# Three-block transformer forward pass with recurrent, dilated, sparse and gated linear attention

A Trainium2 kernel in Tile, and a series of changes to it. Each change is traced through the code, then its result is given.

`weight_plan` lists every weight chunk in the order of use. The host packs the chunks into units of at most 1024 columns, and `Weights` streams those units by DMA and splits them on ScalarE and VectorE into high and low F32R parts. `gemm` takes chunks strictly in that order and multiplies each by the split activations with three TensorE matmuls (`mm3`) into a PSUM tile from the eight `ps` slots, which an `evac` callback then reads. Attention and recurrence work runs as Python generators in `bg`, which `tick` steps between matmuls and `force` steps when a gemm needs an operand. Pools `p2`, `p4`, `small` and `ps` hand out the buffers by tag, and Tile generates the semaphores from the recorded reads and writes.

## The inputs

The reference program's inputs, by name, type and shape:

~~~text
x: float32 [1, 512, 1024]
norm_mix: float32 [2, 1024]
norm_ffn: float32 [2, 1024]
hgrn_w_in: float32 [1, 1024, 4096]
hgrn_lb_logits: float32 [3, 1024]
hgrn_out_norm: float32 [1, 128]
hgrn_w_out: float32 [1, 1024, 1024]
attn_w_qkv: float32 [1, 1024, 4608]
attn_w_out: float32 [1, 1536, 1024]
ffn_w_in: float32 [2, 1024, 5632]
ffn_w_down: float32 [2, 2816, 1024]
final_norm: float32 [1024]
norm_mix_2: float32 [1, 1024]
w_in_2: float32 [1, 1024, 4904]
cmp_pe_k_2: float32 [1, 32, 64]
cmp_pe_v_2: float32 [1, 32, 64]
cmp_k_w1_2: float32 [1, 2048, 128]
cmp_k_w2_2: float32 [1, 128, 64]
cmp_v_w1_2: float32 [1, 2048, 128]
cmp_v_w2_2: float32 [1, 128, 64]
gla_gate_w2_2: float32 [1, 16, 256]
gla_gate_b_2: float32 [1, 256]
gla_norm_2: float32 [1, 128]
w_up_nsa_2: float32 [1, 512, 1024]
w_up_gla_2: float32 [1, 512, 1024]
w_out_2: float32 [1, 1024, 1024]
norm_ffn_2: float32 [1, 1024]
w_ffn_gate_2: float32 [1, 1024, 2816]
w_ffn_up_2: float32 [1, 1024, 2816]
w_ffn_down_2: float32 [1, 2816, 1024]
norm_final_2: float32 [1024]
~~~

## The kernel

This version passes the check below. Parts that the changes do not touch are left out, as marked.

~~~python
from collections import deque
import numpy as np
import concourse.bass as bass
import concourse.tile as tile
from concourse import mybir
F32 = mybir.dt.float32
F32R = mybir.dt.float32r
U8 = mybir.dt.uint8
AF = mybir.ActivationFunctionType
ALU = mybir.AluOpType
AX = mybir.AxisListType
S = 512
D = 1024
KD = 8
FF = 22
FH = 11
NEG = -1e30
EPS = 1e-6
UNIT = 1024
VC = {}
_n = 0
for _name, _w in [
# ... lines 23 to 27 left out
NVEC = _n
CC = {}
_n = 0
for _name, _w in [
    ("ident", 128), ("lvl", 384), ("causal", 512), ("prev", 128), ("dil", 128), ("cadd", 128), ("cmul", 128), ("rsel", 4),
]:
    CC[_name] = (_n, _n + _w)
    _n += _w
NCONST = _n
GLA_O = 512 + 768 + 24
def nsa_rows():
    return np.concatenate([np.arange((e * 4 + j) * 64, (e * 4 + j) * 64 + 64) for j in range(4) for e in range(2)])
def weight_plan():
    plan = []
    def fm(name, ks, tiles, lead=1):
        out = []
        groups = [tiles[:lead]] + [[t] for t in tiles[lead:]]
        for grp in groups:
            for k in ks:
                for t in grp:
                    out.append((name, k, t))
        return out
    def cols(o, n=128):
        return np.arange(o, o + n)
    def ffn(name_in, name_down, name_up=None):
        out = []
        for half in range(2):
            tiles = []
            for i in range(FH):
                tiles.append(cols((half * FH + i) * 128))
                tiles.append(cols(FF * 128 + (half * FH + i) * 128))
            out += fm(name_in, range(KD), tiles, 2 if half == 0 else 1)
            out += fm(name_down, range(half * FH, half * FH + FH), [cols(m * 128) for m in range(8)], 2)
        return out
    c = []
    for p in range(4):
        if p % 2 == 0:
            c += [("hin", k, cols(2048 + p * 256, 512)) for k in range(KD)]
        c += fm("hin", range(KD), [cols(p * 256), cols(p * 256 + 128), cols(1024 + p * 256), cols(1024 + p * 256 + 128)])
    c += fm("hin", range(KD), [cols(3072 + h * 128) for h in range(8)])
    c += fm("hout", range(KD), [cols(m * 128) for m in range(8)], 4)
    plan.append(("hgrn", c))
    plan.append(("ffn0", ffn("fin0", "fdn0")))
    c = []
    for t in range(4):
        tiles = [cols(w * 1536 + (g * 4 + t) * 128) for g in range(3) for w in range(3)]
        c += fm("qkv", range(KD), tiles, 2 if t == 0 else 1)
    c += fm("aout", [4 * g + t for t in range(4) for g in (1, 2, 0)], [cols(m * 128) for m in range(8)], 4)
    plan.append(("attn", c))
    plan.append(("ffn1", ffn("fin1", "fdn1")))
    c = []
    o_kv = 512
    o_g = 512 + 768
    o_gq = o_g + 24
    o_gk = o_gq + 256
    o_gv = o_gk + 256
    o_lr = o_gv + 512
    o_rg = o_lr + 16
    o_mg = o_rg + 512
    tok = np.concatenate([cols(o_kv + 3 * 128), cols(o_kv + 5 * 128), cols(o_g, 24), cols(o_lr, 16), cols(o_gv, 512)])
    tiles = [cols(o_kv), cols(o_kv + 128)]
    for j in range(2):
        tiles += [cols(o_gk + j * 128), cols(o_gq + j * 128)]
    c += fm("win2", range(KD), tiles, 2)
    for half in range(2):
        c += [("win2", k, tok[half * 404:half * 404 + 404]) for k in range(KD)]
    qrows = nsa_rows()
    tiles = [cols(o_kv + 256), cols(o_kv + 512)]
    tiles += [qrows[j * 128:j * 128 + 128] for j in range(4)]
    tiles += [cols(o_rg + h * 128) for h in range(4)]
    tiles += [cols(o_mg + i * 1024 + m * 128) for m in range(8) for i in range(2)]
    c += fm("win2", range(KD), tiles)
    for name in ("upg", "upn"):
        c += fm(name, range(4), [cols(m * 128) for m in range(8)], 2)
    c += fm("wout2", range(KD), [cols(m * 128) for m in range(8)], 2)
    plan.append(("blk2", c))
    plan.append(("ffn2", ffn("fin2", "fdn2")))
    return plan
def plan_units(sec, chunks):
    units, cur, w = [], [], 0
    for i, ch in enumerate(chunks):
        n = len(ch[2])
        if w + n > UNIT or (sec == "hgrn" and w and i <= KD):
            units.append((cur, w))
            cur, w = [], 0
        cur.append(ch)
        w += n
    if cur:
        units.append((cur, w))
    return units
def key(x):
    t = getattr(x, "tensor", None)
    return (x[:].tensor if t is None else t).name
def is_ap(x):
    return hasattr(x, "rearrange")
class Clock:
    HOP = 0.4
    def __init__(self):
        self.free = {"pe": 0.0, "v": 0.0, "a": 0.0, "g": 0.0}
        self.written, self.read = {}, {}
    def ready(self, tiles):
        return max([0.0] + [self.written.get(key(t), (0.0, ""))[0] + self.HOP for t in tiles])
    def cost(self, eng, op, out, ins):
        n = 1
        for d in out.shape[1:]:
            n *= d
        if eng == "pe":
            if op == "transpose":
                return 0.107
            if ins[0].dtype == F32:
                return 2 * max(0.08, n * 0.000834)
            return n * 0.000417 if n >= 256 else max(0.08, n * 0.000834)
        if eng == "a":
            return 0.14 + n * 0.00083 if n > 16 else 0.1
# ... lines 142 to 146 left out
    def issue(self, eng, op, outs, ins):
        t = self.free[eng]
        def after(log, x):
            at, who = log.get(key(x), (0.0, eng))
            return at if who == eng else at + self.HOP
        for x in ins:
            t = max(t, after(self.written, x))
        for x in outs:
            t = max(t, after(self.written, x), after(self.read, x))
        t += self.cost(eng, op, outs[0], ins)
        self.free[eng] = t
# ... lines 158 to 160 left out
class Timed:
    def __init__(self, eng, name, clock):
        self.eng, self.name, self.clock = eng, name, clock
    def __getattr__(self, op):
        f = getattr(self.eng, op)
        def call(*args, **kw):
            r = f(*args, **kw)
            outs = [x for x in (kw.get("out"), kw.get("accum_out")) if x is not None]
            ins = [x for n, x in kw.items() if n not in ("out", "accum_out") and is_ap(x)]
            aps = [x for x in args if is_ap(x)]
            if kw.get("out") is None:
                outs.insert(0, aps.pop(0))
            self.clock.issue(self.name, op, outs, aps + ins)
            return r
        return call
class Weights:
    RAW, SPLIT = 3, 3
    def __init__(self, prog, ctx, aps):
        tc = prog.tc
        self.nc, self.v, self.a = tc.nc, prog.v, prog.a
        self.raw_p = ctx.enter_context(tc.tile_pool(name="w_raw", bufs=self.RAW))
        self.sp_p = ctx.enter_context(tc.tile_pool(name="w_split", bufs=self.SPLIT))
        self.units = []
        for sec, chunks in weight_plan():
            off = 0
            for cur, w in plan_units(sec, chunks):
                ap = aps[sec][off:off + 128 * w].rearrange("(p n) -> p n", p=128)
                self.units.append((ap, [len(c[2]) for c in cur], w))
                off += 128 * w
        self.n_dma = self.n_split = 0
        self.raw, self.split = {}, {}
        self.at, self.pos, self.idx = 0, 0, 0
        self.look = 1
    def ahead(self, i):
        while self.n_split < min(i + self.look, len(self.units)):
            u = self.n_split
            self.load(u + 1)
            w = self.units[u][2]
            raw = self.raw.pop(u)
            hi = self.sp_p.tile([128, UNIT], F32R, name="w_hi", tag="w_hi")
            lo = self.sp_p.tile([128, UNIT], F32R, name="w_lo", tag="w_lo")
            self.a.copy(hi[:, :w], raw[:, :w])
            self.v.tensor_sub(lo[:, :w], raw[:, :w], hi[:, :w].bitcast(F32))
            self.split[u] = (hi, lo)
            self.n_split += 1
        self.load(self.n_split + self.RAW - 1)
    def load(self, n):
        while self.n_dma < min(n, len(self.units)):
            u = self.n_dma
            ap, _, w = self.units[u]
            raw = self.raw_p.tile([128, UNIT], F32, name="w_raw", tag="w_raw")
            self.nc.sync.dma_start(raw[:, :w], ap)
            self.raw[u] = raw
            self.n_dma += 1
    def take(self, n):
        ap, widths, w = self.units[self.at]
        if self.idx == 0:
            self.split.pop(self.at - 1, None)
            self.ahead(self.at)
        assert widths[self.idx] == n, (self.at, self.idx, widths, n)
        hi, lo = self.split[self.at]
        r = hi[:, self.pos:self.pos + n], lo[:, self.pos:self.pos + n]
        self.idx += 1
        self.pos += n
        if self.idx == len(widths):
            self.at, self.idx, self.pos = self.at + 1, 0, 0
        return r
class Program:
    def __init__(self, tc, ctx, I, O, dbg=None):
# ... lines 230 to 235 left out
        PS = bass.MemoryType.PSUM
        self.const = ctx.enter_context(tc.tile_pool(name="const", bufs=1))
        self.p2 = ctx.enter_context(tc.tile_pool(name="p2", bufs=27))
        self.p4 = ctx.enter_context(tc.tile_pool(name="p4", bufs=26))
        self.small = ctx.enter_context(tc.tile_pool(name="small", bufs=24))
        self.ps_p = ctx.enter_context(tc.tile_pool(name="ps", bufs=8, space=PS))
        self.bg, self.hooks, self.evq = [], deque(), []
        self.after_norm = None
    def s2(self, name, shape=(128, 512), dt=F32):
        return self.p2.tile(list(shape), dt, name=name, tag="s2")
    def s4(self, name, shape=(128, 2, 512), dt=F32):
        return self.p4.tile(list(shape), dt, name=name, tag="s4")
    def pair(self, name):
        t = self.s4(name, dt=F32R)
        return t[:, 0], t[:, 1]
    def sm(self, name, shape=(128, 4)):
        return self.small.tile(list(shape), F32, name=name, tag="sm")
    def ps(self, shape=(128, 512)):
        return self.ps_p.tile(list(shape), F32, name="ps", tag="ps")
    def dbg(self, name, ap):
        if name in self.dbg_aps:
            self.nc.gpsimd.dma_start(self.dbg_aps[name], ap)
    def spawn(self, gen, needs=(), first=False):
        ent = [gen, self.clock.ready(needs)]
        self.bg.insert(0, ent) if first else self.bg.append(ent)
    def step(self, ent):
        try:
            ent[1] = self.clock.ready(next(ent[0]))
        except StopIteration:
            self.bg.remove(ent)
    def tick(self):
        now = self.clock.free["pe"]
        for ent in self.bg:
            if ent[1] <= now:
                return self.step(ent)
    def force(self):
        self.step(min(self.bg, key=lambda e: e[1]))
    def drain(self):
        while self.bg:
            self.force()
    def tile_end(self, evacs):
        self.evq += evacs
        if self.hooks:
            self.hooks.popleft()()
        if not self.hooks:
            for e in self.evq:
                e()
            self.evq = []
    def mm3(self, out, a, b, first, last):
        self.t.matmul(out, a[1], b[0], start=first, stop=False, skip_group_check=True)
        self.t.matmul(out, a[0], b[0], start=False, stop=False, skip_group_check=True)
        self.t.matmul(out, a[0], b[1], start=False, stop=last, skip_group_check=True)
    def mm(self, out, a, b, first=True, last=True):
        self.t.matmul(out, a, b, start=first, stop=last, skip_group_check=True)
    def tr(self, out, a):
        self.t.transpose(out, a, self.ident)
    def gemm(self, xs, M, evac, lead=1, ms=None):
        K = len(xs)
        groups = [list(range(lead))] + [[m] for m in range(lead, M)]
        for grp in groups:
            accs = {m: self.ps() for m in grp}
            for k in range(K):
                if callable(xs[k]):
                    xs[k] = xs[k]()
                for m in grp:
                    self.mm3(accs[m], self.W.take(128), xs[k], k == 0, k == K - 1)
                    if k == K - 1 and m == grp[-1]:
                        self.tile_end([lambda m=m, ps=accs[m]: evac(m, ps) for m in grp])
                    self.tick()
    def norm_begin(self, gain, pre=None, operands=True):
        self.n_gain, self.n_pre, self.n_ops, self.n_last = gain, pre, operands, None
        self.u = [None] * KD
        self.n_acc = [None, None]
    def norm_feed(self, k):
        x = self.x[k]
        if not self.n_ops and k == KD - 1:
            self.n_last = self.s2("sq")
            self.a.activation(self.n_last, x, AF.Square)
            self.a.activation(x, x, AF.Copy, scale=self.n_gain[:, k:k + 1])
            return
        if self.n_ops:
            gn = self.n_gain[:, k:k + 1]
            hi, lo = self.pair("u")
            self.a.activation(hi, x, AF.Copy, scale=gn)
            self.v.scalar_tensor_tensor(lo, x, gn, hi.bitcast(F32), op0=ALU.mult, op1=ALU.subtract)
            self.u[k] = (hi, lo)
        scales = [1.0] if self.n_pre is None else [1.0, self.n_pre[:, k:k + 1]]
        for i, sc in enumerate(scales):
            if self.n_acc[i] is None:
                self.n_acc[i] = self.s2("sq_acc")
                self.a.activation(self.n_acc[i], x, AF.Square, scale=sc)
            else:
                sq = self.s2("sq")
# ... lines 329 to 353 left out
    def rsqrt_small(self, src):
        rt, r = self.sm("rt"), self.sm("r")
        self.a.activation(rt, src, AF.Sqrt, scale=1.0 / D, bias=self.eps)
        self.v.reciprocal(r, rt)
        return r
    def bcast(self, col, ps=None):
        ps = self.ps() if ps is None else ps
        for b in range(4):
            self.tr(ps[:, 128 * b:128 * b + 128], col[:, b:b + 1].to_broadcast([128, 128]))
        return ps
    def norm_bc(self):
        self.r_bc = self.s2("r_bc")
        self.v.tensor_copy(self.r_bc, self.bcast(self.r_tok))
        if self.after_norm:
            self.after_norm()
            self.after_norm = None
    def split(self, src, name):
        hi, lo = self.pair(name)
        self.a.copy(hi, src)
        self.v.tensor_sub(lo, src, hi.bitcast(F32))
        return hi, lo
    def load_x(self):
        self.x = []
        for k in range(KD):
            x = self.s2("x")
            self.nc.scalar.dma_start(x, self.I["xt"][k])
            self.x.append(x)
    def setup(self):
        nc, I = self.nc, self.I
        self.vec = self.const.tile([128, NVEC], F32, name="vec")
# ... lines 384 to 390 left out
        self.cst = self.const.tile([128, NCONST], F32, name="cst")
        self.ones = self.const.tile([128, 128], F32, name="ones")
        nc.vector.memset(self.ones, 1.0)
        self.eps = self.const.tile([128, 1], F32, name="eps")
# ... lines 395 to 398 left out
        self.lvl = self.const.tile([128, 384], U8, name="lvl")
        self.win_mask = self.cst[:, CC["causal"][0] + 384:CC["prev"][1]]
        self.V = {n: self.vec[:, a:b] for n, (a, b) in VC.items()}
    def decay(self, Q, K, T, Vj, done):
# ... lines 403 to 407 left out
        def sides(X, h):
            return X.rearrange("p a (n two h) -> p a n two h", two=2, h=h)
# ... lines 410 to 421 left out
        for li, h in enumerate((1, 2, 4, 8, 16, 32, 64)):
# ... lines 423 to 446 left out
            T = Tn
# ... lines 448 to 484 left out
    def decay_pv(self, V, Sd, S1, S2):
        ps = self.ps((128, 4, 128))
        for i in range(4):
            blocks = [(Sd[:, i], i)]
            if i % 2:
                blocks.append((S1[:, i // 2], i - 1))
            if i >= 2:
                blocks += [(S2[:, j, 128 * (i - 2):128 * (i - 1)], j) for j in range(2)]
            for n, (sb, j) in enumerate(blocks):
                self.mm(ps[:, i], sb, V[j], n == 0, n == len(blocks) - 1)
        return ps
    def hgrn(self):
        v, a, g = self.v, self.a, self.g
        lb, om = self.const.tile([128, 8], F32, name="lb"), self.const.tile([128, 8], F32, name="om")
        def lower_bounds():
            lg = self.V["lb"].rearrange("p (r k) -> p r k", r=3)
            mxl, ex = self.sm("lb_m", (128, 8)), self.const.tile([128, 3, 8], F32, name="lb_e")
            v.tensor_max(mxl, lg[:, 0], lg[:, 1])
            v.tensor_max(mxl, mxl, lg[:, 2])
            v.tensor_sub(ex, lg, mxl[:, None, :].to_broadcast([128, 3, 8]))
            a.activation(ex, ex, AF.Exp)
            v.tensor_add(lb, ex[:, 0], ex[:, 1])
            v.tensor_add(lb, lb, ex[:, 2])
            v.reciprocal(lb, lb)
            v.tensor_mul(lb, lb, ex[:, 0])
            v.tensor_scalar(om, lb, -1.0, 1.0, op0=ALU.mult, op1=ALU.add)
        self.norm_begin(self.V["mix0"])
        o = [None] * 8
        def done(h, ps):
            o[h] = self.s2("o_n")
            a.activation(o[h], ps, AF.Copy, scale=self.V["hg"])
        def swish(ps, name):
            t, sg = self.s2(name + "_t"), self.s2(name + "_s")
            v.tensor_mul(t, ps, self.r_bc)
            a.activation(sg, t, AF.Sigmoid)
            return t, sg
        for p in range(4):
            if p % 2 == 0:
                VT = [self.s4("V", (128, 2, 512)) for _ in range(2)]
# ... lines 524 to 537 left out
                def evac_v(VT=VT, banks=banks):
                    for b in range(4):
                        a.activation(VT[b // 2][:, b % 2], banks[b], AF.Copy, scale=self.r_tok[:, b:b + 1])
# ... lines 541 to 546 left out
            Q, K, F = self.s4("Q"), self.s4("K"), self.s4("F")
            def evac_qf(i, ps, Q=Q, K=K, F=F, p=p):
                e, h = i % 2, 2 * p + i % 2
                t, sg = swish(ps, "qf")
                if i < 2:
                    g.tensor_mul(Q[:, e], t, sg)
                else:
                    a.activation(F[:, e], sg, AF.Identity, scale=om[:, h:h + 1], bias=lb[:, h:h + 1])
                    a.activation(K[:, e], F[:, e], AF.Identity, scale=-1.0, bias=self.ones[:, 0:1])
# ... lines 556 to 561 left out
        def gate_head(h):
            v.tensor_mul(o[h], o[h], gs[h])
            og[h] = self.split(o[h], "og")
        def evac_g(h, ps):
            t, gs[h] = swish(ps, "g")
            g.tensor_mul(gs[h], t, gs[h])
            for i in range(h):
                if og[i] is None and o[i] is not None:
                    gate_head(i)
        def operand(h):
            while o[h] is None:
                self.force()
            if og[h] is None:
                gate_head(h)
            return og[h]
# ... lines 577 to 579 left out
        self.residual_gemm([lambda h=h: operand(h) for h in range(8)], "ffn0", lead=4)
    def residual_gemm(self, xs, gain_name, lead=2):
        self.norm_begin(self.V[gain_name])
        def evac(m, ps):
            self.v.tensor_add(self.x[m], self.x[m], ps)
            self.norm_feed(m)
        self.gemm(xs, 8, evac, lead=lead)
        self.hooks.extend([self.norm_stats, self.norm_bc])
    def attn(self):
# ... lines 589 to 595 left out
        def tables():
            v.tensor_mul(cosr, cosr, self.r_bc)
            v.tensor_mul(sinr, sinr, self.r_bc)
# ... lines 599 to 601 left out
        def scores(gi, q, k, st):
            w = 256 if gi == 0 else 128
            nb = 2 if gi == 0 else 1
            P = self.s4("P", (128, 4, w)) if gi == 0 else self.s2("P", (128, 4, w))
# ... lines 606 to 628 left out
        def values(gi, vT, st):
            ps = self.ps((128, 4, 128))
            vv = vT.rearrange("p (i r) -> p r i", r=4) if gi else vT.rearrange("p (b i) -> p b i", b=4)
            for b in range(4):
                self.tr(ps[:, b], vv[:, b])
            V = self.s4("V", (128, 4, 128))
            a.copy(V, ps)
            st["v", gi] = V
            yield []
        def merge(hg, st):
            L = self.sm("L", (128, 3, 4))
# ... lines 640 to 645 left out
            X = self.sm("X", (128, 4, 4))
# ... lines 647 to 680 left out
            for gi in (1, 2, 0):
                P, V = st[gi][0], st["v", gi]
                PT = []
# ... lines 684 to 704 left out
        def wait_merge(hg, st):
            while len(st) < 6:
                yield []
            yield [st[2][0]]
            yield from merge(hg, st)
        for hg in range(4):
            st, qk = {}, {}
            def evac(i, ps, st=st, qk=qk):
                gi, w = divmod(i, 3)
                if w == 2:
                    vT = self.s2("vT")
                    v.tensor_mul(vT, ps, self.r_bc)
                    self.spawn(values(gi, vT, st), [vT])
                    return
                t1, t2 = self.s2("t1"), self.s2("t2")
# ... lines 720 to 724 left out
                if w == 1:
                    self.spawn(scores(gi, qk[0], qk[1], st), [qk[0], qk[1]])
            self.gemm(self.u, 9, evac, lead=2 if hg == 0 else 1)
            self.spawn(wait_merge(hg, st))
        self.u = None
        def operand(hg, gi):
            while (hg, gi) not in o:
                self.force()
            return self.split(o.pop((hg, gi)), "ao")
        order = [(hg, gi) for hg in range(4) for gi in (1, 2, 0)]
        self.residual_gemm([lambda i=i: operand(*i) for i in order], "ffn1", lead=4)
    def block2(self):
        v, a, g, t = self.v, self.a, self.g, self.t
# ... lines 738 to 740 left out
        def residual():
            ps = self.bcast(self.r1_tok)
            for k in range(KD):
                v.scalar_tensor_tensor(self.x[k], self.x[k], g1[:, k:k + 1], ps, op0=ALU.mult, op1=ALU.mult)
                if k % 2:
                    yield [self.x[k]]
# ... lines 747 to 753 left out
        gw2 = self.const.tile([16, 256], F32, name="gw2")
        nc.gpsimd.dma_start(gw2, I["gw2"])
        w1 = []
        for i in range(2):
            w1.append([self.s4("w1", (128, 8, 128)) for _ in range(2)])
            for h in range(2):
                nc.gpsimd.dma_start(w1[i][h], I["w1"][i, :, 8 * h:8 * h + 8])
        self.after_norm = lambda: self.spawn(residual(), [self.r_bc])
        kc, vc = self.const.tile([128, 2, 32], F32, name="kc"), self.const.tile([64, 128], F32, name="vc")
        def compress(i, st):
# ... lines 764 to 787 left out
        GK, GF = self.s4("GK"), self.s4("GF")
        GQ = [self.s4("GQ") for _ in range(2)]
# ... lines 790 to 792 left out
        def evac_1(i, ps):
            r = self.r_bc
            if i < 2:
                st = self.s4("st", (128, 2, 512))
                n = 496
                v.tensor_mul(st[0:64, 0, 0:n], ps[0:64, 0:n], r[0:64, 0:n])
# ... lines 799 to 804 left out
            else:
                for e in range(2):
                    sl = slice(64 * e, 64 * e + 64)
                    v.scalar_tensor_tensor(GQ[i // 2 - 1][sl, e], ps[sl], 0.125, r[sl], op0=ALU.mult, op1=ALU.mult)
        self.gemm(self.u, 6, evac_1, lead=2)
        VS = self.s4("VS", (128, 4, 256))
        VV = [self.s4("VV", (128, 2, 4, 128), dt=F32R) for _ in range(2)]
        GL = self.const.tile([128, 4, 40], F32, name="GL")
        VG = [self.s4("VG", (128, 2, 512)) for _ in range(2)]
        for half in range(2):
# ... lines 815 to 825 left out
            for b in range(4):
                r = self.r_tok[:, b:b + 1]
                vg = VG[b // 2][:, b % 2]
                if half == 0:
                    a.activation(VS[:, b], banks[b][:, 0:256], AF.Copy, scale=r)
                    a.activation(GL[:, b], banks[b][:, 256:296], AF.Copy, scale=r)
                    a.activation(vg[:, 0:108], banks[b][:, 296:404], AF.Copy, scale=r)
                else:
                    a.activation(vg[:, 108:512], banks[b][:, 0:404], AF.Copy, scale=r)
        for br in range(2):
            src = VS[:, :, 128 * br:128 * br + 128].rearrange("p b (e d) -> p e b d", e=2)
            a.copy(VV[br][:, :, :, 0:64], src)
            v.tensor_sub(VV[br][:, :, :, 64:128], src, VV[br][:, :, :, 0:64].bitcast(F32))
        gates = self.const.tile([128, 4, 24], F32, name="gates")
        go, rs, obf = [None] * 4, [None] * 4, [None] * 4
        def gla_done(h, ps):
            go[h] = self.s2("go")
            a.activation(go[h], ps, AF.Copy, scale=self.V["gn"])
            gla_gate(h)
        def gla_gate(h):
            if go[h] is not None and rs[h] is not None:
                obf[h] = rs[h]
                g.tensor_mul(obf[h], go[h], rs[h])
        def gla():
# ... lines 850 to 856 left out
            for j in range(2):
                ps = self.ps()
                self.mm(ps, gw2[:, 128 * j:128 * j + 128], lrT)
                z, e = self.s2("z"), self.s2("e")
                v.tensor_scalar(z, ps, self.V["gb"][:, j:j + 1], None, op0=ALU.add)
                v.scalar_tensor_tensor(e, z, -1.0, z, op0=ALU.mult, op1=ALU.max)
                a.activation(e, e, AF.Exp, scale=-1.0)
                a.activation(e, e, AF.Ln, bias=self.ones[:, 0:1])
                v.tensor_scalar(z, z, 0.0, None, op0=ALU.min)
                g.tensor_sub(z, z, e)
                a.activation(GF[:, j], z, AF.Exp, scale=1.0 / 16)
            for j in range(2):
                self.spawn(self.decay(
                    GQ[j], GK[:, j:j + 1], GF[:, j:j + 1],
                    lambda e, i, j=j: VG[i // 2][:, i % 2, 256 * j + 128 * e:256 * j + 128 * e + 128],
                    lambda e, ps, j=j: gla_done(2 * j + e, ps),
                ), [GQ[j], GK])
        self.spawn(gla(), [GL])
# ... lines 875 to 877 left out
        def rope(raw, i):
# ... lines 879 to 885 left out
            parts = [slice(0, 64), slice(64, 128)]
            st = [self.s4("ks", dt=F32R) for _ in range(2)] if i < 2 else self.s4("qs", dt=F32R)
            for e in range(2):
                sl, ot = parts[e], parts[1 - e]
                if i < 2:
                    a.copy(st[e][sl, 0], o[sl])
                    a.copy(st[e][ot, 0], o[sl])
                else:
                    a.copy(st[sl, e], o[sl])
            yield st if i < 2 else [st]
            for e in range(2):
                sl, ot = parts[e], parts[1 - e]
                if i < 2:
                    hi = st[e][sl, 0].bitcast(F32)
                    v.tensor_sub(st[e][sl, 1], o[sl], hi)
                    v.tensor_sub(st[e][ot, 1], o[sl], hi)
                else:
                    v.tensor_sub(st[ot, e], o[sl], st[sl, e].bitcast(F32))
# ... lines 904 to 907 left out
        def gate(j, br):
            return gates.rearrange("p i (e j r) -> p i e j r", e=2, j=4)[:, :, :, j, br]
        def cmp_attn(j):
# ... lines 911 to 913 left out
                self.mm(ps[:, i], q[:, 128 * i:128 * i + 128], kc)
            P = self.s2("Pc", (128, 4, 2, 32))
            m, l = self.sm("cm", (128, 4, 2)), self.sm("cl", (128, 4, 2))
            cadd, cmul = (self.c[n].rearrange("p (i n) -> p i n", n=32)[:, :, None, :].to_broadcast([128, 4, 2, 32]) for n in ("cadd", "cmul"))
            v.tensor_add(P, ps, cadd)
            v.tensor_reduce(m, P, axis=AX.X, op=ALU.max)
            v.tensor_sub(P, P, m[:, :, :, None].to_broadcast([128, 4, 2, 32]))
            a.activation(P, P, AF.Exp)
            yield [P]
            v.tensor_reduce(l, P, axis=AX.X, op=ALU.add)
            v.reciprocal(l, l)
            v.tensor_mul(l, l, gate(j, 0))
            g.tensor_mul(P, P, cmul)
            v.tensor_mul(P, P, l[:, :, :, None].to_broadcast([128, 4, 2, 32]))
            yield [P]
            ps = self.ps((64, 4, 128))
            for i in range(4):
                self.tr(ps[:, i], P[:, i].rearrange("p e n -> p (e n)"))
            PT = self.s2("PcT", (64, 4, 128))
            v.tensor_copy(PT, ps)
            yield [PT]
            ps = self.ps()
            self.mm(ps, vc, PT.rearrange("p i q -> p (i q)"))
            oa[j] = self.s2("oa")
            a.copy(oa[j], ps)
            qraw[j] = None
            yield []
        causal = self.c["causal"]
        def sc_stage(j, e, br):
            q, k = QS[j][:, e], KS[br][e]
            m, l, nm = self.sm("m"), self.sm("l"), self.sm("nm")
            P, off = [], []
            for grp in ((3,), (2,), (1, 0)):
                ps = self.ps()
                p = self.s2("P")
                o = 0
                for i in grp:
                    n = 128 * (i + 1)
                    self.mm(ps[:, o:o + n], q[:, 128 * i:128 * i + 128], k[:, 0, 0:n], True, False)
                    self.mm(ps[:, o:o + n], q[:, 128 * i:128 * i + 128], k[:, 1, 0:n], False, True)
                    P.append((i, p[:, o:o + n], ps[:, o:o + n]))
                    o += n
            for i, p, ps in P:
                n = 128 * (i + 1)
                v.tensor_tensor_reduce(out=p, in0=ps, in1=causal[:, 512 - n:512], op0=ALU.add, op1=ALU.max, scale=1.0, scalar=-3e38, accum_out=m[:, i:i + 1])
            v.tensor_scalar(nm, m, -1.0, None, op0=ALU.mult)
            for i, p, ps in P:
                a.activation(p, p, AF.Exp, bias=nm[:, i:i + 1], accum_out=l[:, i:i + 1])
            return {i: p for i, p, _ in P}, l
        def w_stage(j, e, br, P, l):
            v.reciprocal(l, l)
            v.tensor_mul(l, l, gate(j, br + 1)[:, :, e])
            for i in P:
                v.tensor_scalar(P[i], P[i], l[:, i:i + 1], None, op0=ALU.mult)
        def pt_stage(P):
            out = []
            for grp in ((0,), (1,), (2, 3)):
                ps, pt = self.ps(), self.s4("PT", dt=F32R)
                o = 0
                for kb in grp:
                    o0 = o
                    for i in range(kb, 4):
                        self.tr(ps[:, o:o + 128], P[i][:, 128 * kb:128 * kb + 128])
                        o += 128
                    out.append((kb, pt[:, 0, o0:o], pt[:, 1, o0:o]))
                a.copy(pt[:, 0, 0:o], ps[:, 0:o])
                v.tensor_sub(pt[:, 1, 0:o], ps[:, 0:o], pt[:, 0, 0:o].bitcast(F32))
            return out
        bank = {}
        def pv_stage(j, e, br, PT):
            if br == 0:
                bank[j, e] = self.ps()
            ps = bank[j, e]
            for kb, hi, lo in PT:
                for n, x in enumerate((hi, lo)):
                    self.mm(ps[:, 128 * kb:512], VV[br][:, e, kb], x, br == 0 and kb == 0 and n == 0, br == 1 and kb == 3 and n == 1)
            if br == 1:
                if e == 0:
                    oan[j] = self.s2("nsum")
                tmp, sl = self.s2("pv", (64, 512)), slice(64 * e, 64 * e + 64)
                a.copy(tmp, ps[64:128])
                v.tensor_add(oan[j][sl], ps[0:64], tmp)
                if e == 1:
                    g.tensor_add(oan[j], oan[j], oa[j])
                    ready.append(j)
        ready = []
        def nsa():
            jobs = [(j, e, br) for j in range(4) for e in range(2) for br in range(2)]
            sc, pt = {}, {}
            for n in range(len(jobs) + 2):
                if n < len(jobs):
                    j, e, br = jobs[n]
                    while oa[j] is None or KS[br] is None or QS[j] is None:
                        yield []
                    yield QS[j], KS[br][e]
                    sc[n] = sc_stage(*jobs[n])
                if 0 <= n - 1 < len(jobs):
                    yield sc[n - 1][0].values()
                    w_stage(*jobs[n - 1], *sc[n - 1])
                if 0 <= n - 2 < len(jobs):
                    yield [x for _, _, x in pt[n - 2]]
                    pv_stage(*jobs[n - 2], pt.pop(n - 2))
                if 0 <= n - 1 < len(jobs):
                    yield sc[n - 1][0].values()
                    pt[n - 1] = pt_stage(sc.pop(n - 1)[0])
                yield []
        mg = [None] * 8
        def evac_2(i, ps):
            r = self.r_bc
            if i < 2:
                raw = self.s2("kraw")
                v.tensor_mul(raw, ps, r)
                self.spawn(rope(raw, i), [raw])
            elif i < 6:
                j = i - 2
                qraw[j] = self.s2("qraw")
                v.scalar_tensor_tensor(qraw[j], ps, 0.125, r, op0=ALU.mult, op1=ALU.mult)
                self.spawn(rope(qraw[j], i), [qraw[j]])
                self.spawn(cmp_attn(j), [qraw[j], kc])
            elif i < 10:
                h = i - 6
                t1, sg = self.s2("rs"), self.s2("rsg")
                v.tensor_mul(t1, ps, r)
                a.activation(sg, t1, AF.Sigmoid)
                g.tensor_mul(t1, t1, sg)
                rs[h] = t1
                gla_gate(h)
                if h == 0:
                    self.spawn(nsa())
            else:
                m, s = divmod(i - 10, 2)
                if s == 0:
                    mg[m] = self.s4("mg")
                v.tensor_mul(mg[m][:, s], ps, r)
        self.gemm(self.u, 26, evac_2)
        self.u = None
        def ob(h):
            while obf[h] is None:
                self.force()
            return self.split(obf[h], "ob")
        def oa_t(j):
            while j not in ready:
                self.force()
            return self.split(oan[j], "oan")
        xg, xn = [lambda h=h: ob(h) for h in range(4)], [lambda j=j: oa_t(j) for j in range(4)]
        merged = []
        def merge_g(m, ps):
            a.activation(mg[m], mg[m], AF.Sigmoid)
            v.tensor_mul(mg[m][:, 1], ps, mg[m][:, 1])
        def merge_n(m, ps):
            v.tensor_mul(mg[m][:, 0], ps, mg[m][:, 0])
            g.tensor_add(mg[m][:, 0], mg[m][:, 0], mg[m][:, 1])
            merged.append(self.split(mg[m][:, 0], "mr"))
        self.gemm(xg, 8, merge_g, lead=2)
        self.gemm(xn, 8, merge_n, lead=2)
        self.residual_gemm(merged, "ffn2")
    def ffn(self, gain_name, pre=None, gain=None, operands=True):
        v, a, g = self.v, self.a, self.g
        for half in range(2):
            hh = [None] * FH
            sr = {}
            def evac_up(i, ps):
                if i % 2 == 0:
                    gs, sg = self.s2("gs"), self.s2("sg")
                    v.tensor_mul(gs, ps, self.r_bc)
                    a.activation(sg, gs, AF.Silu)
                    g.tensor_mul(sg, sg, self.r_bc)
                    sr[i // 2] = sg
                else:
                    h = self.s2("h")
                    v.tensor_mul(h, ps, sr.pop(i // 2))
                    hh[i // 2] = self.split(h, "h")
            self.gemm(self.u, 2 * FH, evac_up, lead=2 if half == 0 else 1)
            if half == 1:
                self.norm_begin(self.V[gain_name] if gain_name else gain, pre=pre, operands=operands)
            def evac_dn(m, ps):
                if half == 1 and m == KD - 1:
                    a.activation(self.sm("warm", (128, 1)), self.eps, AF.Sqrt)
                v.tensor_add(self.x[m], self.x[m], ps)
                if half == 1:
                    self.norm_feed(m)
            self.gemm(hh, 8, evac_dn, lead=2)
        self.hooks.extend([self.norm_stats, self.norm_bc])
    def finish(self):
        self.hooks.clear()
        self.norm_stats()
        ps = self.bcast(self.r_tok)
        r = self.s2("r_bc")
        self.a.copy(r, ps)
        for k in (0, 1, 2, 3, 7, 4, 5, 6):
            if k % 4 == 3:
                self.g.tensor_mul(self.x[k], self.x[k], r)
            else:
                self.v.tensor_mul(self.x[k], self.x[k], ps)
            self.nc.sync.dma_start(self.O["out"][k], self.x[k])
    def run(self, ctx, stop=None):
# ... lines 1110 to 1121 left out
        g12 = self.const.tile([128, 8], F32, name="g12")
# ... lines 1123 to 1131 left out
    def dump(self):
        while self.hooks:
            self.hooks.popleft()()
        for k in range(KD):
            self.nc.sync.dma_start(self.O["out"][k], self.x[k])
def consts():
    c = np.zeros((128, NCONST), np.float32)
    def put(n, v):
        a, b = CC[n]
        c[:, a:b] = v.reshape(128, b - a)
# ... lines 1142 to 1147 left out
    put("lvl", lvl)
    put("causal", np.where(np.arange(512)[None] <= 384 + p[:, None], 0, NEG).astype(np.float32))
    put("prev", np.where(p[None] >= p[:, None], 0, NEG).astype(np.float32))
    put("dil", np.where((p[None] <= p[:, None]) & ((p[:, None] - p[None]) % 4 == 0), 0, NEG).astype(np.float32))
# ... lines 1152 to 1158 left out
def rope_tables():
    inv = 1.0 / (np.float32(10000.0) ** (np.arange(0, 128, 2, dtype=np.float32) / np.float32(128)))
    ang = (np.arange(S, dtype=np.float32)[None] * inv.astype(np.float32)[:, None]).astype(np.float32)
    c, s = np.cos(ang.astype(np.float64)), np.sin(ang.astype(np.float64))
    return np.stack([np.concatenate([c, c]), np.concatenate([s, -s])]).astype(np.float32)
def rope2_tables():
    inv = np.float32(500000.0) ** (-np.arange(8, dtype=np.float32) / np.float32(8))
    ang = (np.arange(S, dtype=np.float32)[None] * inv.astype(np.float32)[:, None]).astype(np.float64)
    c, s = np.ones((2, 64, S)), np.zeros((2, 64, S))
    c[:, 0:8] = c[:, 8:16] = np.cos(ang)
    s[:, 0:8], s[:, 8:16] = -np.sin(ang), np.sin(ang)
    sw = np.zeros((128, 128), np.float32)
    for e in (0, 64):
        for d in range(8):
            sw[e + d + 8, e + d] = sw[e + d, e + d + 8] = 1.0
    return np.stack([c.reshape(128, S), s.reshape(128, S)]).astype(np.float32), sw
def perms():
    p = np.arange(128)
    a = np.stack([(p[None] == 32 * b + p[:, None] // 4) for b in range(4)], axis=1).astype(np.float32)
    return np.stack([a, a.transpose(2, 1, 0)])
def feat(a):
    return np.asarray(a, np.float32).reshape(-1, 128).T
def host_arrays(inp):
    f = {k: np.asarray(v) for k, v in inp.items()}
    mats = {
        "hin": f["hgrn_w_in"][0], "hout": f["hgrn_w_out"][0],
        "fin0": f["ffn_w_in"][0], "fdn0": f["ffn_w_down"][0], "fin1": f["ffn_w_in"][1], "fdn1": f["ffn_w_down"][1],
        "qkv": f["attn_w_qkv"][0], "aout": f["attn_w_out"][0],
        "win2": f["w_in_2"][0], "upn": f["w_up_nsa_2"][0][nsa_rows()], "upg": f["w_up_gla_2"][0], "wout2": f["w_out_2"][0],
        "fin2": np.concatenate([f["w_ffn_gate_2"][0], f["w_ffn_up_2"][0]], axis=1), "fdn2": f["w_ffn_down_2"][0],
    }
    arrays = {"xt": np.ascontiguousarray(f["x"][0].T).reshape(KD, 128, S)}
    for sec, chunks in weight_plan():
        parts = []
        for cur, w in plan_units(sec, chunks):
            parts.append(np.concatenate([mats[n][128 * k:128 * k + 128][:, c] for n, k, c in cur], axis=1).ravel())
        arrays[sec] = np.concatenate(parts)
    lg = f["hgrn_lb_logits"].reshape(3, 8, 128).transpose(2, 0, 1).reshape(128, 24)
# ... lines 1197 to 1206 left out
    for n in ("cmp_k_w2_2", "cmp_v_w2_2"):
        small.append(np.concatenate([f[n][0], f[n][0]], axis=1))
    for n in ("cmp_pe_k_2", "cmp_pe_v_2"):
        small.append(f[n][0].reshape(2, 16, 64).transpose(0, 2, 1).reshape(128, 16))
    small.append(np.zeros((128, 96), np.float32))
    arrays["small"] = np.concatenate(small, axis=1)
    arrays["w1"] = np.stack([f[n][0].reshape(2, 16, 64, 128).transpose(0, 2, 1, 3).reshape(128, 16, 128) for n in ("cmp_k_w1_2", "cmp_v_w1_2")])
    arrays["gw2"] = f["gla_gate_w2_2"][0]
    return arrays
def kernel(**inputs):
# ... lines 1217 to 1221 left out
    I = {n[3:]: nc.dram_tensor(n, a.shape, mybir.dt.from_np(a.dtype), kind="ExternalInput").ap() for n, a in arrays.items()}
    O = {"out": nc.dram_tensor("out", (KD, 128, S), F32, kind="ExternalOutput").ap()}
# ... lines 1224 to 1229 left out
~~~

## The check

Each version is built for the chip and then run in the instruction-level simulator with its race detector on. The run must end, and the outputs must be finite and agree with the reference within bounds. A version can fail by a data race (a PSUM bank conflict among them), a semaphore race, a deadlock, NaN or inf, wrong values, a read of memory that it has not written, or a refusal by the build. The simulator fills memory that was never written with NaN and refuses most reads of bytes that still belong to an earlier tile. Tile gives a tile its slot at its first write; tiles of one tag take their slots in the order in which the code first writes them, while other ready work may be reordered; a deadlock over slots is found when the kernel is built.

## Change 1, to the kernel above

~~~diff
--- before.py
+++ after.py
@@ -97,8 +97,9 @@
     tiles += [cols(o_rg + h * 128) for h in range(4)]
     tiles += [cols(o_mg + i * 1024 + m * 128) for m in range(8) for i in range(2)]
     c += fm("win2", range(KD), tiles)
-    for name in ("upg", "upn"):
-        c += fm(name, range(4), [cols(m * 128) for m in range(8)], 2)
+    for m in range(0, 8, 2):
+        c += fm("upg", range(4), [cols(m * 128), cols(m * 128 + 128)], 2)
+        c += fm("upn", range(4), [cols(m * 128), cols(m * 128 + 128)], 2 if m == 0 else 1)
     c += fm("wout2", range(KD), [cols(m * 128) for m in range(8)], 2)
     plan.append(("blk2", c))
     plan.append(("ffn2", ffn("fin2", "fdn2")))
~~~

The change reorders the `upg` and `upn` chunks in `weight_plan` so that pairs of column tiles alternate between the two matrices, and leaves the `gemm` calls in `block2` as they are. Two things are to be checked: whether each `take(128)` in the `xg` and `xn` gemms receives the matrix, row block and column tile it multiplies, and whether host packing and `Weights.units` still agree on unit boundaries and offsets.

`gemm(xg, 8, merge_g, lead=2)` calls `take(128)` 32 times: tiles 0 and 1 together under each `k`, then tiles 2 to 7 one at a time over `k` 0 to 3. `gemm(xn, 8, merge_n, lead=2)` takes the next 32 in the same pattern. The plan now lists 8 `upg` chunks, 8 `upn` chunks, 8 `upg` chunks and so on. Takes 1 to 8 match. Takes 9 to 12 serve `m` = 2 with `xg[0]` to `xg[3]`, and receive `upn` chunks (k, tile) = (0,0), (0,1), (1,0), (1,1). That is the other matrix, with row blocks and column tiles mixed in one accumulator. The `xn` gemm starts at chunk 33, which is `upg` tile 4.

For `blk2`, `plan_units` looks only at `len(ch[2])`, 128 for all 64 chunks, so the cuts stay. `host_arrays` and `Weights.units` both walk `weight_plan()`, so offsets agree. `assert widths[self.idx] == n` compares 128 with 128 and stops nothing. The wrong products go through `merged` and `residual_gemm` into `self.x`, so the output is wrong.

Verdict: it gives wrong values.

Result: the version gave wrong values.

~~~text
output 0 (1, 512, 1024): relative error 1.325e+00 (under 2e-2 is asked for); farthest at (0, 153, 840): -2.795607566833496 for 3.3905913829803467
~~~

## Change 2, to the kernel above

~~~diff
--- before.py
+++ after.py
@@ -97,8 +97,9 @@
     tiles += [cols(o_rg + h * 128) for h in range(4)]
     tiles += [cols(o_mg + i * 1024 + m * 128) for m in range(8) for i in range(2)]
     c += fm("win2", range(KD), tiles)
-    for name in ("upg", "upn"):
-        c += fm(name, range(4), [cols(m * 128) for m in range(8)], 2)
+    for m in range(0, 8, 2):
+        c += fm("upg", range(4), [cols(m * 128), cols(m * 128 + 128)], 2)
+        c += fm("upn", range(4), [cols(m * 128), cols(m * 128 + 128)], 2 if m == 0 else 1)
     c += fm("wout2", range(KD), [cols(m * 128) for m in range(8)], 2)
     plan.append(("blk2", c))
     plan.append(("ffn2", ffn("fin2", "fdn2")))
@@ -1057,15 +1058,21 @@
             return self.split(oan[j], "oan")
         xg, xn = [lambda h=h: ob(h) for h in range(4)], [lambda j=j: oa_t(j) for j in range(4)]
         merged = []
-        def merge_g(m, ps):
+        accs = {}
+        def merge(m):
+            pn, pg = accs[m]
             a.activation(mg[m], mg[m], AF.Sigmoid)
-            v.tensor_mul(mg[m][:, 1], ps, mg[m][:, 1])
-        def merge_n(m, ps):
-            v.tensor_mul(mg[m][:, 0], ps, mg[m][:, 0])
+            v.tensor_mul(mg[m][:, 0], pn, mg[m][:, 0])
+            v.tensor_mul(mg[m][:, 1], pg, mg[m][:, 1])
             g.tensor_add(mg[m][:, 0], mg[m][:, 0], mg[m][:, 1])
             merged.append(self.split(mg[m][:, 0], "mr"))
-        self.gemm(xg, 8, merge_g, lead=2)
-        self.gemm(xn, 8, merge_n, lead=2)
+        for m in range(0, 8, 2):
+            ng, nn = [], []
+            self.gemm(xg, 2, lambda _, ps: ng.append(ps), lead=2)
+            self.gemm(xn, 2, lambda _, ps: nn.append(ps), lead=2 if m == 0 else 1)
+            for i in range(2):
+                accs[m + i] = nn[i], ng[i]
+                merge(m + i)
         self.residual_gemm(merged, "ffn2")
     def ffn(self, gain_name, pre=None, gain=None, operands=True):
         v, a, g = self.v, self.a, self.g
~~~

The change alternates `upg` and `upn` by pairs of column tiles in `weight_plan` and in `block2`, where one `merge` per tile now reads both accumulators. Two things are to be checked: whether the order of `fm` chunks equals the order of `take` calls for every `lead`, and whether the eight `ps` slots suffice while `ng` accumulators stay unread and `oa_t` forces `nsa`.

`fm("upg", ...)` with lead 2 lists both tiles of a pair under each `k`, and `gemm(xg, 2, ..., lead=2)` has `grp` [0, 1] and takes the same 8 chunks in that order. For `upn`, both sides use lead 2 at `m == 0` and lead 1 afterwards, which is tile by tile over `k`. Four passes consume all 64 chunks in order. `xs[k] = xs[k]()` keeps the split operands in `xg` and `xn` for the later passes. In the first `xn` gemm the 4 `xg` pairs stand in `p4` beside 8 `mg`, 4 `ks`, 2 `VV` and 3 `PT` tiles and at most 4 of `qs` and `xn`, since `xn[j]` is split after the last read of `QS[j]`: 25 of 26 slots.

In the first `xn` gemm, `ng` holds 2 slots, and from `k` = 0 on the `upn` accumulators hold 2 more. `ob` has by then returned for all four heads, so every `gla_done` has read its tile. `oa_t` forces `nsa`: `bank` holds 1 slot from a `br == 0` job until the next job reads it, and `sc_stage` writes 3 tiles before its reductions. That makes 2 + 2 + 1 + 3 = 8. `pt_stage` reads each `ps` before writing the next. `merge` reads all four accumulators before the next pass, so the slots suffice.

Verdict: it passes the check.

Result: the version passed the check.

## Change 3, on top of change 2

~~~diff
--- before.py
+++ after.py
@@ -97,9 +97,8 @@
     tiles += [cols(o_rg + h * 128) for h in range(4)]
     tiles += [cols(o_mg + i * 1024 + m * 128) for m in range(8) for i in range(2)]
     c += fm("win2", range(KD), tiles)
-    for m in range(0, 8, 2):
-        c += fm("upg", range(4), [cols(m * 128), cols(m * 128 + 128)], 2)
-        c += fm("upn", range(4), [cols(m * 128), cols(m * 128 + 128)], 2 if m == 0 else 1)
+    for name in ("upg", "upn"):
+        c += fm(name, range(4), [cols(m * 128) for m in range(8)], 2)
     c += fm("wout2", range(KD), [cols(m * 128) for m in range(8)], 2)
     plan.append(("blk2", c))
     plan.append(("ffn2", ffn("fin2", "fdn2")))
~~~

The change returns the `upg` and `upn` chunks in `weight_plan` to one whole matrix after the other, while `block2` keeps its gemms that alternate by pairs of column tiles. Two things are to be checked: whether host packing and `Weights.units` still cut the `blk2` section at the same offsets, and whether every `take(128)` in those gemms returns the chunk that matches its operand and output tile.

All 64 `upg` and `upn` chunks are 128 wide, and for `blk2` `plan_units` looks only at `len(ch[2])`. The order of names does not move a cut. `host_arrays` packs, and `Weights.units` addresses, by walking the same `weight_plan()`, so each offset holds the chunk that the plan names there.

`block2` takes 8 chunks for `xg`, then 8 for `xn`, four times over. The plan now lists 32 `upg` chunks and then 32 `upn` chunks. Chunks 1 to 8 are `upg` tiles 0 and 1 under each `k`, as the first `xg` gemm wants. Chunks 9 to 16 are `upg` tiles 2 and 3, tile by tile, and go to the first `xn` gemm. With lead 2, `xn[0]` meets row blocks 0 and 1 of tile 2 in two accumulators, and `xn[1]` meets row blocks 2 and 3. The third `xg` gemm starts at chunk 33, the first of `upn`. `take` asserts only the width, 128 each time. `merge` multiplies the wrong `pn` and `pg` into `merged`, and `residual_gemm` adds the result to `self.x`, so the output is wrong.

Verdict: it gives wrong values.

Result: the version gave wrong values.

~~~text
output 0 (1, 512, 1024): relative error 1.324e+00 (under 2e-2 is asked for); farthest at (0, 442, 817): -2.9050309658050537 for 3.4182252883911133
~~~
